# Rescheduling of the delta-rule tail and differential attention: new mix point, new PSUM bank order, expert work moved between slots, softmax normalisation deferred to the value product

A Trainium2 kernel in raw Bass, reviewed for correctness before it was run.

## The reference

~~~python
import math
import jax
import jax.numpy as jnp
from jax import lax
import numpy as np
D_MODEL = 1024
BATCH = 1
SEQ = 512
DEPTH = 2
MIX_WIDTH = D_MODEL
GDN_HEADS = 4
GDN_DK = D_MODEL // 8
GDN_DV = D_MODEL // 8
GDN_CONV = 4
GDN_CHUNK = 64
GDN_QK = GDN_HEADS * GDN_DK
GDN_V = GDN_HEADS * GDN_DV
SC_WIDTH = D_MODEL // 4
SC_CONV = 3
DIFF_HEADS = 4
DIFF_DV = D_MODEL // 16
DIFF_DQK = DIFF_DV // 2
DIFF_QK = DIFF_HEADS * 2 * DIFF_DQK
DIFF_V = DIFF_HEADS * DIFF_DV
ATTN_BLOCK = 128
REL_BUCKETS = 32
REL_MAX_DIST = 128
PEER_HEADS = 8
PEER_KEYS = 128
PEER_EXPERTS = PEER_KEYS * PEER_KEYS
PEER_TOPK = 16
PEER_DKEY = D_MODEL // 4
PEER_BLOCK = 128
EPS = 1e-6
IN_SPLITS = (GDN_QK, GDN_QK, GDN_V, GDN_V, GDN_HEADS, GDN_HEADS,
             SC_WIDTH, SC_WIDTH, SC_WIDTH,
             DIFF_QK, DIFF_QK, DIFF_V)
IN_WIDTH = 2 * GDN_QK + 2 * GDN_V + 2 * GDN_HEADS + 3 * SC_WIDTH + 2 * DIFF_QK + DIFF_V
kernel_name = 'hybrid_gdn_shortconv_diffattn_peer'
def rms_norm(x, gain):
    xf = x.astype(jnp.float32)
    y = xf * lax.rsqrt(jnp.mean(xf * xf, axis=-1, keepdims=True) + EPS)
    return (y * gain.astype(jnp.float32)).astype(x.dtype)
def l2_norm(x):
    xf = x.astype(jnp.float32)
    return (xf * lax.rsqrt(jnp.sum(xf * xf, axis=-1, keepdims=True) + EPS)).astype(x.dtype)
def causal_depthwise_conv(x, w):
    width, ch = w.shape
    return lax.conv_general_dilated(
        x, w[:, None, :].astype(x.dtype), window_strides=(1,), padding=[(width - 1, 0)],
        dimension_numbers=('NWC', 'WIO', 'NWC'), feature_group_count=ch)
def gated_delta_rule(q, k, v, g, beta):
    b, s, h, dk = q.shape
    dv = v.shape[-1]
    nc = s // GDN_CHUNK
    f32 = jnp.float32
    def chunks(t):
        t = t.reshape((b, nc, GDN_CHUNK, h) + t.shape[3:])
        return jnp.moveaxis(t, (1, 3), (0, 2))
    qc = chunks(q.astype(f32) * (dk ** -0.5))
    kc = chunks(k.astype(f32))
    vc = chunks(v.astype(f32))
    gc = jnp.cumsum(chunks(g.astype(f32)), axis=-1)
    bc = chunks(beta.astype(f32))
    idx = jnp.arange(GDN_CHUNK)
    tril = idx[:, None] >= idx[None, :]
    strict = idx[:, None] > idx[None, :]
    decay = jnp.exp(jnp.where(tril, gc[..., :, None] - gc[..., None, :], -jnp.inf))
    kb = kc * bc[..., None]
    vb = vc * bc[..., None]
    lower = jnp.where(strict, jnp.einsum('nbhid,nbhjd->nbhij', kb, kc) * decay, 0.0)
    eye = jnp.eye(GDN_CHUNK, dtype=f32)
    tmat = lax.linalg.triangular_solve(eye + lower, jnp.broadcast_to(eye, lower.shape),
                                       left_side=True, lower=True, unit_diagonal=True)
    u = jnp.einsum('nbhij,nbhjd->nbhid', tmat, vb)
    w = jnp.einsum('nbhij,nbhjd->nbhid', tmat, kb * jnp.exp(gc)[..., None])
    qk_intra = jnp.where(tril, jnp.einsum('nbhid,nbhjd->nbhij', qc, kc) * decay, 0.0)
    def step(state, inp):
        q_i, k_i, u_i, w_i, g_i, a_i = inp
        v_new = u_i - jnp.einsum('bhcd,bhde->bhce', w_i, state)
        o = (jnp.einsum('bhcd,bhde->bhce', q_i * jnp.exp(g_i)[..., None], state)
             + jnp.einsum('bhij,bhje->bhie', a_i, v_new))
        g_last = g_i[..., -1]
        state = (state * jnp.exp(g_last)[..., None, None]
                 + jnp.einsum('bhcd,bhce->bhde', k_i * jnp.exp(g_last[..., None] - g_i)[..., None], v_new))
        return state, o
    state0 = jnp.zeros((b, h, dk, dv), f32)
    _, o = lax.scan(step, state0, (qc, kc, u, w, gc, qk_intra))
    return jnp.moveaxis(o, (0, 2), (1, 3)).reshape(b, s, h, dv)
def gdn_mixer(q, k, v, z, b_logit, a_logit, conv_w, a_log, dt_bias, out_norm):
    bsz, s, _ = q.shape
    dt = q.dtype
    qkv = jax.nn.silu(causal_depthwise_conv(jnp.concatenate([q, k, v], axis=-1), conv_w))
    q, k, v = jnp.split(qkv, [GDN_QK, 2 * GDN_QK], axis=-1)
    q = l2_norm(q.reshape(bsz, s, GDN_HEADS, GDN_DK))
    k = l2_norm(k.reshape(bsz, s, GDN_HEADS, GDN_DK))
    v = v.reshape(bsz, s, GDN_HEADS, GDN_DV)
    beta = jax.nn.sigmoid(b_logit.astype(jnp.float32))
    g = -jnp.exp(a_log.astype(jnp.float32)) * jax.nn.softplus(a_logit.astype(jnp.float32) + dt_bias.astype(jnp.float32))
    o = gated_delta_rule(q, k, v, g, beta)
    o = rms_norm(o, out_norm) * jax.nn.silu(z.reshape(bsz, s, GDN_HEADS, GDN_DV).astype(jnp.float32))
    return o.reshape(bsz, s, GDN_V).astype(dt)
def short_conv_mixer(gate_b, gate_c, hx, conv_w):
    return gate_b * causal_depthwise_conv(gate_c * hx, conv_w)
def rel_bucket(rel):
    max_exact = REL_BUCKETS // 2
    n = jnp.maximum(rel, 0)
    large = max_exact + (jnp.log(jnp.maximum(n, max_exact).astype(jnp.float32) / max_exact)
                         / math.log(REL_MAX_DIST / max_exact) * (REL_BUCKETS - max_exact)).astype(jnp.int32)
    large = jnp.minimum(large, REL_BUCKETS - 1)
    return jnp.where(n < max_exact, n, large)
def diff_attention(q, k, v, q_gain, k_gain, lam_params, subln, rel_bias, lambda_init):
    bsz, s, _ = q.shape
    f32 = jnp.float32
    q = rms_norm(q.reshape(bsz, s, DIFF_HEADS, 2, DIFF_DQK), q_gain) * (DIFF_DQK ** -0.5)
    k = rms_norm(k.reshape(bsz, s, DIFF_HEADS, 2, DIFF_DQK), k_gain)
    v = v.reshape(bsz, s, DIFF_HEADS, DIFF_DV)
    lp = lam_params.astype(f32)
    lam = jnp.exp(jnp.sum(lp[0] * lp[1])) - jnp.exp(jnp.sum(lp[2] * lp[3])) + lambda_init
    nqb = s // ATTN_BLOCK
    qb = q.reshape(bsz, nqb, ATTN_BLOCK, DIFF_HEADS, 2, DIFF_DQK).transpose(1, 0, 3, 4, 2, 5)
    kt = k.transpose(0, 2, 3, 1, 4)
    vt = v.transpose(0, 2, 1, 3)
    k_pos = jnp.arange(s)
    def block(args):
        q_blk, i = args
        q_pos = i * ATTN_BLOCK + jnp.arange(ATTN_BLOCK)
        rel = q_pos[:, None] - k_pos[None, :]
        bias = jnp.moveaxis(rel_bias[rel_bucket(rel)], -1, 0).astype(f32)
        logits = jnp.einsum('bhmqd,bhmkd->bhmqk', q_blk, kt).astype(f32) + bias[None, :, None]
        logits = jnp.where(rel >= 0, logits, -jnp.inf)
        p = jax.nn.softmax(logits, axis=-1)
        attn = p[:, :, 0] - lam * p[:, :, 1]
        return jnp.einsum('bhqk,bhkd->bhqd', attn.astype(vt.dtype), vt)
    o = lax.map(block, (qb, jnp.arange(nqb)))
    o = o.transpose(1, 0, 3, 2, 4).reshape(bsz, s, DIFF_HEADS, DIFF_DV)
    o = rms_norm(o, subln) * (1.0 - lambda_init)
    return o.reshape(bsz, s, DIFF_V)
def peer_ffn(x, w_q, sub_keys, u_tab, v_tab):
    bsz, s, d = x.shape
    t = bsz * s
    xf = x.reshape(t, d)
    q = (xf @ w_q).reshape(t, PEER_HEADS, 2, PEER_DKEY // 2)
    scores = jnp.einsum('thpd,hpnd->thpn', q, sub_keys).astype(jnp.float32)
    s_top, i_top = lax.top_k(scores, PEER_TOPK)
    cand = (s_top[:, :, 0, :, None] + s_top[:, :, 1, None, :]).reshape(t, PEER_HEADS, PEER_TOPK * PEER_TOPK)
    cand_idx = (i_top[:, :, 0, :, None] * PEER_KEYS + i_top[:, :, 1, None, :]).reshape(t, PEER_HEADS, PEER_TOPK * PEER_TOPK)
    best, pos = lax.top_k(cand, PEER_TOPK)
    expert_idx = jnp.take_along_axis(cand_idx, pos, axis=-1)
    gates = jax.nn.softmax(best, axis=-1)
    nb = t // PEER_BLOCK
    def block(args):
        x_blk, idx_blk, g_blk = args
        hid = jax.nn.gelu(jnp.einsum('td,thkd->thk', x_blk, u_tab[idx_blk]), approximate=False)
        coef = (g_blk * hid.astype(jnp.float32)).astype(x_blk.dtype)
        return jnp.einsum('thk,thkd->td', coef, v_tab[idx_blk])
    out = lax.map(block, (xf.reshape(nb, PEER_BLOCK, d),
                          expert_idx.reshape(nb, PEER_BLOCK, PEER_HEADS, PEER_TOPK),
                          gates.reshape(nb, PEER_BLOCK, PEER_HEADS, PEER_TOPK)))
    return out.reshape(bsz, s, d)
def setup_inputs(seed: int = 0) -> dict:
    key = jax.random.key(seed)
    ks = jax.random.split(key, 20)
    f32 = jnp.float32
    def nrm(k, shape, scale):
        return jax.random.normal(k, shape, f32) * scale
    dt = jnp.exp(jax.random.uniform(ks[6], (DEPTH, GDN_HEADS), f32, math.log(1e-3), math.log(1e-1)))
    return {
        'x': nrm(ks[0], (BATCH, SEQ, D_MODEL), 1.0),
        'rel_bias': nrm(ks[1], (REL_BUCKETS, DIFF_HEADS), 0.5),
        'attn_norm': 1.0 + nrm(ks[2], (DEPTH, D_MODEL), 0.02),
        'w_in': nrm(ks[3], (DEPTH, D_MODEL, IN_WIDTH), D_MODEL ** -0.5),
        'gdn_conv': nrm(ks[4], (DEPTH, GDN_CONV, 2 * GDN_QK + GDN_V), GDN_CONV ** -0.5),
        'gdn_a_log': jnp.log(jax.random.uniform(ks[5], (DEPTH, GDN_HEADS), f32, 1.0, 16.0)),
        'gdn_dt_bias': dt + jnp.log(-jnp.expm1(-dt)),
        'gdn_out_norm': 1.0 + nrm(ks[7], (DEPTH, GDN_DV), 0.02),
        'sc_conv': nrm(ks[8], (DEPTH, SC_CONV, SC_WIDTH), SC_CONV ** -0.5),
        'diff_q_norm': 1.0 + nrm(ks[9], (DEPTH, DIFF_DQK), 0.02),
        'diff_k_norm': 1.0 + nrm(ks[10], (DEPTH, DIFF_DQK), 0.02),
        'diff_lambda': nrm(ks[11], (DEPTH, 4, DIFF_DQK), 0.1),
        'diff_subln': 1.0 + nrm(ks[12], (DEPTH, DIFF_DV), 0.02),
        'w_out': nrm(ks[13], (DEPTH, MIX_WIDTH, D_MODEL), MIX_WIDTH ** -0.5),
        'ffn_norm': 1.0 + nrm(ks[14], (DEPTH, D_MODEL), 0.02),
        'peer_wq': nrm(ks[15], (DEPTH, D_MODEL, PEER_HEADS * PEER_DKEY), D_MODEL ** -0.5),
        'peer_keys': nrm(ks[16], (DEPTH, PEER_HEADS, 2, PEER_KEYS, PEER_DKEY // 2), (PEER_DKEY // 2) ** -0.5),
        'peer_u': nrm(ks[17], (DEPTH, PEER_EXPERTS, D_MODEL), D_MODEL ** -0.5),
        'peer_v': nrm(ks[18], (DEPTH, PEER_EXPERTS, D_MODEL), 0.25),
    }
def reference(x, rel_bias, attn_norm, w_in, gdn_conv, gdn_a_log, gdn_dt_bias, gdn_out_norm,
              sc_conv, diff_q_norm, diff_k_norm, diff_lambda, diff_subln, w_out, ffn_norm,
              peer_wq, peer_keys, peer_u, peer_v):
    offsets = np.cumsum(IN_SPLITS)[:-1].tolist()
    h = x
    for l in range(DEPTH):
        lambda_init = 0.8 - 0.6 * math.exp(-0.3 * l)
        n = rms_norm(h, attn_norm[l])
        proj = n @ w_in[l]
        gq, gk, gv, gz, gb, ga, sb, sc, sh, dq, dk, dv = jnp.split(proj, offsets, axis=-1)
        y_gdn = gdn_mixer(gq, gk, gv, gz, gb, ga, gdn_conv[l], gdn_a_log[l], gdn_dt_bias[l], gdn_out_norm[l])
        y_sc = short_conv_mixer(sb, sc, sh, sc_conv[l])
        y_diff = diff_attention(dq, dk, dv, diff_q_norm[l], diff_k_norm[l], diff_lambda[l],
                                diff_subln[l], rel_bias, lambda_init)
        mixed = jnp.concatenate([y_gdn.astype(h.dtype), y_sc.astype(h.dtype), y_diff.astype(h.dtype)], axis=-1)
        h = h + mixed @ w_out[l]
        h = h + peer_ffn(rms_norm(h, ffn_norm[l]), peer_wq[l], peer_keys[l], peer_u[l], peer_v[l])
    return h
_drawn_inputs = setup_inputs
def setup_inputs(seed=0):
    import zlib
    import numpy as np
    out = dict(_drawn_inputs(seed))
    spreads = {}
    factors = {'gdn_out_norm': 3.085, 'diff_q_norm': 3.234, 'diff_k_norm': 3.213, 'diff_subln': 3.407}
    for name, (base, spread) in spreads.items():
        noise = np.random.default_rng([zlib.crc32(name.encode()), seed]).standard_normal(out[name].shape)
        drawn = base * np.exp(spread * noise) if base else spread * noise
        out[name] = jnp.asarray(drawn.astype(out[name].dtype))
    for name, factor in factors.items():
        out[name] = (out[name] * factor).astype(out[name].dtype)
    return out
~~~

## The kernel before

This version passed the check below.

Parts that the change does not touch are left out, as marked.

~~~python
import math
from contextlib import ExitStack
import concourse.bass as bass
import numpy as np
from concourse import mybir
P = 128
D = 1024
SEQ = 512
DEPTH = 2
TILES = SEQ // P
PAIRS = DEPTH * TILES
KC = D // P
EPS = 1e-6
GH = 4
TAPS = 4
SC_TAPS = 3
IN_W = 3592
C_Z, C_B, C_A, C_SC, C_DQ, C_DV = 1536, 2048, 2052, 2056, 2824, 3336
BLK = IN_W // 8
BUCKETS = 32
MASK_ROW = BUCKETS
ROWS_OH = 64
MASKED = -1e30
GW = 1024
STRIP = 896
EXPERTS = 16384
TOPK = 16
PH = 8
K = PH * TOPK
UNIT = 4
HALF = K // 2
NV = HALF // UNIT
EARLY = 4
SLOTS = 16
LEVELS = 7
WSLOTS = 4
W_ITEMS = 28
PG, PA, P_CW, P_SW, P_ON, P_QG, P_SUB, P_NA, P_DT, P_LAM, P_OFF = 0, 1024, 1032, 1080, 1086, 1214, 1278, 1342, 1346, 1350, 1351
P_W = 1352
PROJ = {"solo": (["nT0", "nT1"] + [f"pj{b}" for b in range(4)], [f"pj{b}" for b in range(4, 8)]),
        "lead": (["nT0", "nT1", "kT0", "kT1"] + [f"{n}{b}" for b in range(4) for n in ("pj", "pk")], [f"{n}{b}" for b in range(4, 8) for n in ("pj", "pk")]),
        "follow": ([], [])}
MIXERS = (["sT0", "sT1", "gcum", "grow"]
          + ["cN0", "cN1", "cN2", "qhT", "khT", "kbT", "kk", "qk", "qgT", "X0"]
          + [f"{n}{m}" for m in range(1, LEVELS - 1) for n in ("X", "D", "DT")] + ["dT", "X6", "DT6"]
          + ["wT", "vn", "oo", "sn", "lg00", "lg01", "yT"]
          + [n for h in range(1, 4) for n in (f"lg{h}0", f"lg{h}1", f"aT{h-1}", f"pv{h-1}")] + ["aT3", "pv3", "zT"]
          + ["op0", "op1", "mT0", "mT1"] + [f"wq{i}" for i in range(4)] + [f"qT{i}" for i in range(4)] + [f"sc{i}" for i in range(4)])
SELECT = "sc:G r0:V r1:V r2:CV r3:V r5:V r9:V r11:V r13:V r15:V r17:V r20:V r21:V"
PLAN = {
    "first": "n0:LVVVVVVVVVVVVUUUUUU pj0:UUUU pj1:UUUU pj2:UUUU pj3:UUUU xT:UUU pj4:UUU pj5:UUU pj6:UUU pj7:UUU conv:UUU cN:UUU kbT:UUU X0:UUU "
            "L1:UUUU L2:UUUU L3:UUUU L4:UUUU L5:UUUG L6:CSUU vn:UU sn:UVV y:V at1:UUUUUV at2:UUUUUV at3:UUUUUV pv3:UUUUUV op0:UUUUUUUUH op1:UUUUUV nm:UU "
            "wq0:UUUUU wq1:UUUUU wq2:UUUUU wq3:UUUUU " + SELECT,
    "lead": "n0:L n1:UUUUUUUU pj0:UUUUUUU pj1:UUUUUUUV pj2:UUUUUUU pj3:UUUUUUUV xT:U pj4:UUUU pj5:UUUUV pj6:UUUUV pj7:UUUUUUUUU conv:V "
            "cN:UV kbT:UV X0:V L1:UUUV L2:UV L3:UV L4:UGV L5:U L6:UUS vn:UUUUUC sn:HV y:V at1:UUUUUV at2:UUUUUV at3:UUUUUV pv3:UUUUU op0:UUUUUUUU op1:UUUUUV nm:U "
            "wq0:UUUUUU wq1:UUUUUV wq2:UUUUU wq3:UUUUV " + SELECT,
    "follow": "n0:LUUUUUUV pj0:UUUU pj1:UUUU pj2:UUUU pj3:UUUU xT:UUV pj4:UU pj5:UUV pj6:UU pj7:UUV conv:UUV cN:UUV kbT:UUV "
              "X0:UUV L1:UUUV L2:UU L3:UUV L4:UU L5:UUV L6:UUU vn:UUUUUUU sn:UUUV y:GSH at1:CUUUU at2:UUUUUVV at3:UUUUUVV pv3:UUUUUVV op0:UUUUUUUUUV op1:UUUUUU nm:UU "
              "wq0:UUUUUUU wq1:UUUUUUU wq2:UUUUUUU wq3:UUUUUUUV " + SELECT,
    None: "end:L" + "UUUUUV" * 12 + "UUUUGUUUUSHUUUUC" + "UUUUV" * 14 + "GVVC" + "V" * NV}
def sequence(plan, first=False):
    out, row, n = [], 0, dict.fromkeys("ULHGCS", 0)
    n["V"] = EARLY
    for part in plan.split():
        where, kinds = part.split(":")
        for kind in kinds:
            if not (first and kind == "V" and n["V"] < NV):
                out.append((where, kind, n[kind], row))
                row += {"U": 1, "V": UNIT}.get(kind, 0)
            n[kind] += 1
    assert n["U"] == K and n["V"] in (2 * NV + EARLY, 3 * NV) and [n[k] for k in "LHGCS"] == [1, 1, 2, 2, 1] and row % SLOTS == 0
    return out
def rows_of(seq):
    return [(kind, n) for _, kind, n, _ in seq for _ in range({"U": 1, "V": UNIT}.get(kind, 0))]
ORDER = {**{m: sequence(PLAN[m]) for m in PLAN}, "first": sequence(PLAN["first"], True), "solo": []}
LAST = rows_of(ORDER["first"])[-SLOTS:]
assert all(rows_of(ORDER[m])[-SLOTS:] == LAST for m in ("lead", "follow"))
QUARTER = P // UNIT
WBUFS = 4
AHEAD = 2
BANKS = 4
TAIL_PRODUCTS = {**{f"op{b}": 16 + 2 * b for b in range(2)}, **{f"wq{b}": 20 + 2 * b for b in range(4)}}
PRODUCTS = {"solo": {**{f"pj{b}": 2 * b for b in range(8)}, **TAIL_PRODUCTS, **{f"pk{b}": W_ITEMS + 2 * b for b in range(8)}}, "lead": {**{f"pk{b}": 2 * b for b in range(8)}, **TAIL_PRODUCTS},
            "follow": TAIL_PRODUCTS}
FIRST_ITEM = {"solo": 0, "lead": 0, "follow": 16}
BANK, FULL = {}, {}
# ... lines 87 to 90 left out
def build(nc, x, rel_bias, attn_norm, w_in, gdn_conv, gdn_a_log, gdn_dt_bias, gdn_out_norm, sc_conv, diff_q_norm,
# ... lines 92 to 94 left out
    ALU = mybir.AluOpType
    ACT = mybir.ActivationFunctionType
    AX = mybir.AxisListType.X
    ctx = ExitStack()
    with ctx:
        def sb(name, cols, dt=f32):
            return ctx.enter_context(nc.sbuf_tensor(name, [P, cols], dt))
        def sem(name):
            return ctx.enter_context(nc.semaphore(name))
# ... lines 104 to 110 left out
        proj, projB = sb("proj", IN_W), sb("projB", IN_W)
        par = sb("par", P_W)
        state = sb("state", GH * P)
        strip = sb("strip", 4 * STRIP)
# ... lines 115 to 130 left out
        work = [ctx.enter_context(nc.psum_tensor(f"work{b}", [P, 512], f32)) for b in range(BANKS)]
        accs = ctx.enter_context(nc.psum_tensor("accs", [P, D], f32))
        n2U = ctx.enter_context(nc.psum_tensor("n2U", [P, D], f32))
# ... lines 134 to 148 left out
        S = Turn([{n: sem(f"{n}_{p}") for n in late_names} for p in range(2)], {n: sem(n) for n in step_names})
        full = Turn([[sem(f"bank_full{b}_{p}") for b in range(BANKS)] for p in range(2)])
        free = Turn([[sem(f"bank_free{b}_{p}") for b in range(BANKS)] for p in range(2)])
        TURN = {"solo": 0, "lead": 0, "follow": 1, None: 0}
        def turn(a, first):
            cur[0] = 1 if first else TURN[a]
        def stale():
            p = 1 - cur[0]
            return list(S.always.values()) + list(S.sets[p].values()) + full.sets[p] + free.sets[p]
        row_in = [sem(f"row{r}") for r in range(SLOTS)]
        usedU, usedV, idx_ready, idxR_ready, blocks_ready = sem("usedU"), sem("usedV"), sem("idx_ready"), sem("idxR_ready"), sem("blocks_ready")
# ... lines 160 to 177 left out
        conv_x, conv_y, sT, xs, tapv = ar[:, 0:1572], ar[:, 1572:3108], ar[:, 3108:3876], ar[:, 3876:4136], ar[:, 4136:5672]
        sq, kb, qhT, khT, kbT, qgT = ar[:, 0:1024], ar[:, 1024:1536], ar[:, 1536:2048], ar[:, 2048:2560], ar[:, 2560:3072], ar[:, 3072:3584]
        et, lt, xm, mxa = ar[:, 3584:4096], ar[:, 4096:4608], ar[:, 4608:5120], ar[:, 5120:5632]
        mxb, tm = ar[:, 0:512], ar[:, 512:1024]
# ... lines 182 to 239 left out
        def _(sp):
            h3, x3 = hbuf[:].rearrange("p (t d) -> p t d", t=TILES), x[0].rearrange("(t p) d -> p t d", p=P)
            sp.dma_start(h3[:, 0:1], x3[:, 0:1]).then_inc(pro_load, 16)
            sp.dma_start(par[:, PA:PA + KC], attn_norm[0].rearrange("(k p) -> p k", p=P), allow_slow_non_contiguous=True).then_inc(pro_gain, 16)
            sp.dma_start(bucket_of[0:ROWS_OH], bucket_onehot).then_inc(pro_bias, 16)
            sp.dma_start(bias_of[0:BUCKETS], rel_bias).then_inc(pro_bias, 16)
# ... lines 246 to 288 left out
        def _(pool):
# ... lines 290 to 338 left out
            def gather(table, idx, row):
                s = row % SLOTS
                nc.gpsimd.indirect_dma_start(ring[:, s * D:(s + 1) * D], None, table, bass.IndirectOffsetOnAxis(ap=idx, axis=0)).then_inc(row_in[s], 16)
            def step(t, a, gathered, first=False):
                if not gathered:
# ... lines 344 to 362 left out
        def _(act):
            now = [0]
            def filled(name):
# ... lines 366 to 370 left out
                return work[b]
            def empty(name, dst, cols, scale=None, src=None):
                w = filled(name)
                s = w[:, 0:cols] if src is None else src(w)
                kw = {} if scale is None else {"scale": scale}
                nc.scalar.activation(dst, s, ACT.Copy, **kw).then_inc(free[BANK[mode[0]][name][0]], 1)
            def got(name, dst):
                empty(name, dst, 512)
            def got_normed(name, dst, i):
                w = filled(name)
                for k in range(4):
                    ins = nc.scalar.activation(dst[:, P * k:P * k + P], w[:, P * k:P * k + P], ACT.Copy, scale=par[:, PA + 4 * i + k:PA + 4 * i + k + 1])
                ins.then_inc(free[BANK[mode[0]][name][0]], 1)
            roots = [0]
            def root(n):
                roots[0] += 1
                act.wait_ge(S["var_ready"], roots[0])
                nc.scalar.activation(sd[:, 0:n], var[:, 0:n], ACT.Sqrt).then_inc(S["sd_ready"], 1)
            def coef_blocks(t, first, q):
# ... lines 390 to 393 left out
                for r in range(UNIT):
                    d, kk = UNIT * (q % WBUFS) + r, UNIT * unit_of(q) + r
                    nc.scalar.activation(wv[:, d * QUARTER:(d + 1) * QUARTER], stack[:], ACT.Copy, scale=coefR[:, kk:kk + 1]).then_inc(blocks_ready, 1)
            def blocks_to(t, first, q):
                for i in range(q if q % NV == 0 else q + AHEAD, min(q + AHEAD, q // NV * NV + NV - 1) + 1):
                    coef_blocks(t, first, i)
            def stage_a(j, mix, u, first):
# ... lines 401 to 404 left out
                if not follow:
                    act.wait_ge(S["h_copied"], 1)
                    nc.scalar.activation(proj[:, 1024:2048], proj[:, 0:1024], ACT.Square, accum_out=ssq[:, 0:1]).then_inc(S["ssq_ready"], 1)
                    root(1)
                mix("n1")
                if lead:
                    act.wait_ge(S["h_copied"], 2)
                    nc.scalar.activation(proj[:, 2048:3072], n2A[:], ACT.Square, accum_out=ssq[:, 0:1]).then_inc(S["ssq_ready"], 1)
                    root(1)
                if not follow:
                    for i in range(2):
# ... lines 416 to 419 left out
                def proj_out(b):
                    mix(f"pj{b}")
                    if follow:
                        return
                    empty(f"pj{b}", proj[:, b * BLK:(b + 1) * BLK], BLK)
                    if lead:
                        empty(f"pk{b}", projB[:, b * BLK:(b + 1) * BLK], BLK)
                for b in range(4):
                    proj_out(b)
                for i in range(3):
                    empty(f"xT{i}", v3(conv_x, 12, 131)[:, 4 * i:4 * i + 4, 3:131], 512, src=lambda w: v3(w[:], 4, P))
                mix("xT")
                proj_out(4)
# ... lines 433 to 443 left out
                got("sT0", sT[:, 0:512])
                empty("sT1", sT[:, 512:768], 256)
                mix("conv")
                empty("gcum", small[:, 84:92], 8)
                act.wait_ge(S["gc_ready"], 1)
                nc.scalar.activation(eg, gc, ACT.Exp).then_inc(S["eg_ready"], 1)
# ... lines 450 to 453 left out
                for i in range(3):
                    got(f"cN{i}", proj[:, 512 * i:512 * i + 512])
                mix("cN")
                root(8)
                mix("kbT")
                got("qhT", qhT)
                got("khT", khT)
                got("kbT", kbT)
                got("qgT", qgT)
                mix("X0")
                for m in range(1, LEVELS):
                    mix(f"L{m}")
                    if m == 3:
                        root(16)
                    if m == LEVELS - 1:
                        w = filled("dT")
                        jj = j % TILES
                        nc.scalar.activation(qTa, w[:, 0:256], ACT.Copy)
                        kdst = v3(keyT[:], 2, SEQ)[:, :, bass.ds(jj * P, P)]
                        nc.scalar.activation(kdst, v3(w[:, 256:512], 2, P), ACT.Copy).then_inc(free[BANK[mode[0]]["dT"][0]], 1)
                        nc.scalar.activation(vcache[:, bass.ds(jj * 256, 256)], raw()[:, C_DV:C_DV + 256], ACT.Copy).then_inc(S["kv_stored"], 1)
                    got(f"X{m}", xm)
                empty("wT", nwT, 512, scale=-1.0)
                got("vn", vnew)
                got("oo", osb)
                mix("vn")
                mix("sn")
                root(4)
                if not u:
                    act.wait_ge(pro_strip, 64)
                for h in range(4):
                    o = h * STRIP + 384
                    jj = j % TILES
                    nc.scalar.activation(win[:, 512 * h:512 * h + 512], strip[:, bass.ds(o - 128 * jj, 512)], ACT.Copy).then_inc(S["window_ready"], 1)
                got("yT", nT[:, 0:512])
                mix("y")
                for h in range(4):
                    for m in range(2):
                        act.wait_ge(S["lg_ready"], 2 * h + m + 1)
                        o = ((h % 2) * 2 + m) * 512
                        nc.scalar.activation(lgs[:, o:o + 512], lgs[:, o:o + 512], ACT.Exp, bias=lneg[:, 2 * h + m:2 * h + m + 1],
                                             accum_out=lsum[:, 2 * h + m:2 * h + m + 1]).then_inc(S["exp_ready"], 1)
                    if h:
                        mix(f"at{h}")
                        got(f"aT{h-1}", aTs[:, 512 * ((h - 1) % 2):512 * ((h - 1) % 2) + 512])
                        empty(f"pv{h-1}", od[:, 64 * (h - 1):64 * h], 64)
                got("aT3", aTs[:, 512:1024])
                empty("pv3", od[:, 192:256], 64)
                mix("pv3")
                root(4)
                empty("zT", nT[:, 768:1024], 256)
                mix("op0")
                mix("op1")
                act.wait_ge(S["lg_ready"], 8)
                if not u:
                    act.wait_ge(pro_scr, 16 * 7)
                act.dma_start(keysT, keys_scr[bass.ds(layer(j), 1)].rearrange("o p n -> p (o n)")).then_inc(S["keys_loaded"], 16)
                mix("nm")
                act.wait_ge(S["h_copied"], {"solo": 2, "lead": 3, "follow": 1}[mode[0]])
                nc.scalar.activation(junk, n2A[:], ACT.Square, accum_out=ssq[:, 0:1]).then_inc(S["ssq_ready"], 1)
                root(1)
                for i in range(2):
                    got(f"mT{i}", nT[:, 512 * i:512 * i + 512])
                if solo:
                    act.wait_ge(pro_rest, 16)
                    nc.scalar.activation(projB[:, 0:D], hbuf[:, D:2 * D], ACT.Square, accum_out=ssq[:, 0:1]).then_inc(S["ssq_ready"], 1)
                    root(1)
                    act.wait_ge(S["normed"], 3)
                for i in range(4):
# ... lines 523 to 531 left out
                def second_out(blocks):
                    for b in blocks:
                        if solo:
                            empty(f"pk{b}", projB[:, b * BLK:(b + 1) * BLK], BLK)
                if solo:
                    for i in range(2):
                        got_normed(f"kT{i}", nT[:, 512 * i:512 * i + 512], i)
                if follow and not first:
                    act.wait_ge(S["normed"], 1)
                    act.dma_start(par[:], par_scr[1:2].rearrange("o p n -> p (o n)")).then_inc(S["par_loaded"], 16)
                for c in range(2):
                    for i in range(8):
# ... lines 544 to 590 left out
            def prepare(name):
                if name == "pj2":
                    exps()
                if name == "conv":
                    strips_out()
                if name in ("at1", "at2"):
                    keys_back(4 * int(name[2]) - 4)
            act.drain().then_inc(act_end, 1)
# ... lines 599 to 622 left out
        def _(pe):
# ... lines 624 to 670 left out
            def stage_a(j, mix):
# ... lines 672 to 708 left out
                for i in range(3):
                    flip(f"cN{i}", blocks(conv_y[:, 512 * i:512 * i + 512], 4))
                mix("cN")
                pe.wait_ge(S["qk_scaled"], 1)
                flip("qhT", blocks(qn, 4))
                flip("khT", blocks(kn, 4))
                pe.wait_ge(S["kb_ready"], 1)
                flip("kbT", blocks(kb, 4))
                mix("kbT")
                for n in ("qhT", "khT", "kbT"):
                    out_of(n)
                heads("kk", [(khT[:, h * P:(h + 1) * P], kbT[:, h * P:(h + 1) * P]) for h in range(GH)])
                heads("qk", [(khT[:, h * P:(h + 1) * P], qhT[:, h * P:(h + 1) * P]) for h in range(GH)])
                pe.wait_ge(S["qg_ready"], 1)
                flip("qgT", blocks(qn, 4))
                pe.wait_ge(S["mx_ready"], 1)
                heads("X0", [(mxa[:, h * P:(h + 1) * P], ident[:]) for h in range(GH)])
                mix("X0")
                for m in range(1, LEVELS):
                    mx = (mxa, mxb)[m % 2]
# ... lines 729 to 731 left out
                    pe.wait_ge(S["mx_ready"], m + 1)
                    out_of(f"D{m-1}" if m > 1 else "X0")
                    heads(f"X{m}", [(mx[:, h * P:(h + 1) * P], tm[:, h * P:(h + 1) * P]) for h in range(GH)])
                    mix(f"L{m}")
                    out_of(f"X{m}")
                    if m == 1:
                        pe.wait_ge(S["TT_ready"], 1)
                    else:
                        out_of(f"DT{m-1}")
                    if m < LEVELS - 1:
                        heads(f"D{m}", [(ttm[:, h * P:(h + 1) * P], xm[:, h * P:(h + 1) * P]) for h in range(GH)])
                    heads(f"DT{m}", [(xm[:, h * P:(h + 1) * P], ttm[:, h * P:(h + 1) * P]) for h in range(GH)])
                out_of(f"DT{LEVELS-1}")
                pe.wait_ge(S["kd_ready"], 1)
                heads("wT", [(kb[:, h * P:(h + 1) * P], ttm[:, h * P:(h + 1) * P]) for h in range(GH)])
                out_of("wT")
                out_of("qgT")
                w = fill("vn")
                for h in range(GH):
                    s = slice(h * P, (h + 1) * P)
                    nc.tensor.matmul(w[:, s], ttm[:, s], vb[:, s], start=True, stop=False)
                    ins = nc.tensor.matmul(w[:, s], nwT[:, s], state[:, s], start=False, stop=True)
                filled("vn", ins)
                mix("vn")
                out_of("vn")
                pe.wait_ge(S["at_ready"], 1)
                w = fill("oo")
                for h in range(GH):
                    s = slice(h * P, (h + 1) * P)
                    nc.tensor.matmul(w[:, s], qgT[:, s], state[:, s], start=True, stop=False)
                    ins = nc.tensor.matmul(w[:, s], et[:, s], vnew[:, s], start=False, stop=True)
                filled("oo", ins)
                heads("sn", [(kn[:, h * P:(h + 1) * P], vnew[:, h * P:(h + 1) * P]) for h in range(GH)])
                mix("sn")
                out_of("dT")
                pe.wait_ge(S["kv_stored"], 1)
                def logits(h):
                    for m in range(2):
                        name = f"lg{h}{m}"
                        w = fill(name)
                        b, o = h // 2, 32 * (2 * (h % 2) + m)
                        filled(name, nc.tensor.matmul(w[:], qTa[o:o + 32, b * P:(b + 1) * P], keyT[o:o + 32, b * SEQ:(b + 1) * SEQ], start=True, stop=True))
                def values(h):
                    pe.wait_ge(S["attn_ready"], h + 1)
                    lg = lgs[:, (h % 2) * 1024:(h % 2) * 1024 + 512]
                    flip(f"aT{h}", blocks(lg, 4))
                    out_of(f"aT{h}")
                    w = fill(f"pv{h}")
                    for kt in range(TILES):
                        ins = nc.tensor.matmul(w[:, 0:64], aTs[:, 512 * (h % 2) + kt * P:512 * (h % 2) + (kt + 1) * P],
                                               vcache[:, kt * 256 + 64 * h:kt * 256 + 64 * h + 64], start=(kt == 0), stop=(kt == 3))
                    filled(f"pv{h}", ins)
                logits(0)
                pe.wait_ge(S["y_ready"], 1)
                flip("yT", blocks(osb, 4))
                mix("y")
                for h in range(1, 4):
                    logits(h)
                    mix(f"at{h}")
                    values(h - 1)
                values(3)
                mix("pv3")
                pe.wait_ge(S["yd_ready"], 1)
                flip("zT", blocks(od, 2))
                out_of("yT")
                out_of("zT")
                pe.wait_ge(S["ysc_ready"], 1)
                for i in range(2):
                    product(j, (f"op{i}",), 16 + 2 * i, 512)
                    mix(f"op{i}")
                mix("nm")
                pe.wait_ge(S["normed"], {"solo": 2, "lead": 3, "follow": 1}[mode[0]])
                for i in range(2):
                    flip(f"mT{i}", blocks(n2A[:, 512 * i:512 * i + 512], 4))
                for i in range(2):
                    out_of(f"mT{i}")
# ... lines 808 to 856 left out
            def prepare(name):
                if name == "pj2":
                    tap_columns()
                if name == "conv":
                    bias_strips()
                if name in ("at1", "at2"):
                    key_columns(4 * int(name[2]) - 4)
            pe.wait_ge(pro_pool, 2)
# ... lines 865 to 885 left out
        def _(dve):
            count = {}
            V = nc.vector
            def link(ins, signal="dve_chain"):
# ... lines 890 to 893 left out
                dve.wait_ge(*signal)
            def filled(name, j=None):
                b, o = BANK[mode[0]][name]
                if name in PRODUCTS[mode[0]]:
# ... lines 898 to 904 left out
            roots = [0]
            def root(n, width):
                V.tensor_scalar(var[:, 0:n], ssq[:, 0:n], 1.0 / width, EPS, ALU.mult, ALU.add).then_inc(S["var_ready"], 1)
                roots[0] += 1
# ... lines 909 to 937 left out
            def stage_a(j, mix, u, first):
# ... lines 939 to 943 left out
                V.tensor_copy(ccur, cut(carry, 1, j))
                V.tensor_copy(coff, par[:, P_OFF:P_OFF + 1])
                x3, y3, t3 = v3(conv_x, 12, 131), v3(conv_y, 12, P), v3(tapv, 12, P)
                link(V.tensor_copy(x3[:, :, 0:3], v3(hist[:], 12, 3)))
                if not follow:
                    dve.wait_ge(S["ssq_ready"], 1)
                    root(1, D)
                    V.tensor_scalar(proj[:, 0:1024], proj[:, 0:1024], rstd[:, 0:1], None, ALU.mult).then_inc(S["normed"], 1)
                if lead:
                    link(V.tensor_copy(n2A[:], cut(hbuf, D, (j + 1) % TILES)), "h_copied")
                    dve.wait_ge(S["ssq_ready"], 2)
                    root(1, D)
                    V.tensor_scalar(n2A[:], n2A[:], rstd[:, 0:1], None, ALU.mult).then_inc(S["normed"], 1)
                mix("n1")
                for b in range(4):
                    mix(f"pj{b}")
                for i in range(3):
                    emptied(f"xT{i}")
                cw = v3(par[:, P_CW:P_CW + 48], 12, TAPS)
                def tap(t):
                    link(V.tensor_tensor(t3, x3[:, :, t:t + P], rep(cw[:, :, t], 2, P), ALU.mult))
# ... lines 965 to 969 left out
                if not follow:
                    emptied("pj4")
                link(V.tensor_tensor(xa, raw()[:, C_A:C_A + 4], par[:, P_DT:P_DT + 4], ALU.add))
                link(V.tensor_scalar(ga1, xa, -1.0, None, ALU.mult))
                link(V.tensor_tensor(ga1, ga1, xa, ALU.min), "gate_arg")
                tap(2)
                mix("pj5")
                dve.wait_ge(S["gate_exp"], 1)
                link(V.tensor_scalar(ga1, ga1, 1.0, None, ALU.add), "gate_arg")
                tap(3)
                mix("pj6")
                dve.wait_ge(S["gate_ln"], 1)
                link(V.scalar_tensor_tensor(out=g, in0=xa, scalar=0.0, in1=ga2, op0=ALU.max, op1=ALU.add))
                link(V.tensor_tensor(g, g, par[:, P_NA:P_NA + 4], ALU.mult), "g_ready")
                link(V.tensor_copy(v3(gbc, 4, P), rep(g, 2, P)), "g_ready")
                link(V.tensor_scalar(v3(hist[:], 12, 3), x3[:, :, P:P + 3], ccur, None, ALU.mult))
                mix("pj7")
                emptied("sT0")
                emptied("sT1")
                s3, sw = v3(xs, 2, P + 2), v3(par[:, P_SW:P_SW + 6], 2, SC_TAPS)
                ya, yb = v3(tapv[:, 0:256], 2, P), v3(tapv[:, 256:512], 2, P)
                link(V.tensor_copy(s3[:, :, 0:2], v3(shist[:], 2, 2)))
# ... lines 992 to 996 left out
                link(V.tensor_tensor(nT[:, 512:768], tapv[:, 0:256], sT[:, 0:256], ALU.mult), "ysc_ready")
                link(V.tensor_scalar(v3(shist[:], 2, 2), s3[:, :, P:P + 2], ccur, None, ALU.mult))
                mix("conv")
                emptied("gcum")
                link(V.tensor_tensor(gdif, gl, gc, ALU.subtract), "gc_ready")
                w, fr = filled("grow")
                link(V.tensor_tensor(v3(et, 4, P), v3(w[:], 4, P), rep(gc, 2, P), ALU.subtract), fr)
                link(V.tensor_scalar(et, et, 0.0, None, ALU.min), "et_arg")
                mix("cN")
                emptied("cN0")
                emptied("cN1")
                qk = proj[:, 0:1024]
                squares(sq, qk, 8, P)
                root(8, 1.0)
                link(V.tensor_scalar(rstd[:, 0:4], rstd[:, 0:4], P ** -0.5, None, ALU.mult))
                link(V.tensor_tensor(v3(qk, 8, P), v3(qk, 8, P), rep(rstd[:, 0:8], 2, P), ALU.mult), "qk_scaled")
                dve.wait_ge(S["gb_sig"], 1)
                link(V.tensor_tensor(v3(kb, 4, P), v3(kn, 4, P), rep(beta, 2, P), ALU.mult), "kb_ready")
                emptied("cN2")
                link(V.tensor_tensor(v3(vb, 4, P), v3(vb, 4, P), rep(beta, 2, P), ALU.mult))
                mix("kbT")
                dve.wait_ge(S["eg_ready"], 3)
                filled("qhT")
                link(V.tensor_tensor(v3(qn, 4, P), v3(qn, 4, P), rep(eg, 2, P), ALU.mult), "qg_ready")
                filled("kbT")
                link(V.tensor_tensor(v3(kb, 4, P), v3(kb, 4, P), rep(eg, 2, P), ALU.mult))
                link(V.tensor_tensor(v3(kn, 4, P), v3(kn, 4, P), rep(ed, 2, P), ALU.mult), "kd_ready")
# ... lines 1024 to 1033 left out
                level(1)
                mix("X0")
                w, fr = filled("X0")
                link(V.tensor_tensor(v3(tm, 4, P), rep(ident[:], 1, 4), v3(w[:], 4, P), ALU.subtract), fr)
                filled("qgT")
                link(V.tensor_tensor(v3(ttm, 4, P), rep(ident[:], 1, 4), v3(mxa, 4, P), ALU.subtract), "TT_ready")
                dqk = raw()[:, C_DQ:C_DQ + 512]
                for m in range(1, LEVELS):
                    if m + 1 < LEVELS:
                        level(m + 1)
                    mix(f"L{m}")
                    if m == 2:
                        squares(dsq, dqk, 16, 32)
                    if m == 3:
                        root(16, 32)
                        link(V.tensor_tensor(v3(dqk, 16, 32), v3(dqk, 16, 32), rep(rstd[:, 0:16], 2, 32), ALU.mult))
                        d4 = dqk.rearrange("p (a b c) -> p a b c", a=2, b=8)
                        link(V.tensor_tensor(d4, d4, rep(v3(par[:, P_QG:P_QG + 64], 2, 32), 2, 8), ALU.mult), "dqk_ready")
                    if m < LEVELS - 1:
                        w, fr = filled(f"D{m}")
                        link(V.tensor_tensor(tm, tm, w[:], ALU.subtract), fr)
                    w, fr = filled(f"DT{m}")
                    link(V.tensor_tensor(ttm, ttm, w[:], ALU.subtract), fr)
                mix("vn")
                w, fr = filled("sn")
                link(V.tensor_tensor(v3(state[:], 4, P), v3(state[:], 4, P), rep(egl, 2, P), ALU.mult))
                link(V.tensor_tensor(state[:], state[:], w[:], ALU.add), fr)
                link(V.tensor_scalar(state[:], state[:], ccur, None, ALU.mult))
                mix("sn")
                emptied("oo")
                squares(dsq, osb, 4, P)
                root(4, P)
                link(V.tensor_tensor(v3(osb, 4, P), v3(osb, 4, P), rep(rstd[:, 0:4], 2, P), ALU.mult))
                link(V.tensor_tensor(v3(osb, 4, P), v3(osb, 4, P), rep(par[:, P_ON:P_ON + P], 1, 4), ALU.mult))
                dve.wait_ge(S["z_silu"], 1)
                link(V.tensor_tensor(osb, osb, raw()[:, C_Z:C_Z + 512], ALU.mult), "y_ready")
                mix("y")
                def logits(h):
                    dve.wait_ge(S["window_ready"], 4)
                    if h >= 2:
                        filled(f"aT{h-2}")
                    for m in range(2):
                        w, fr = filled(f"lg{h}{m}")
                        i = 2 * h + m
                        o = ((h % 2) * 2 + m) * 512
                        link(V.tensor_tensor_reduce(out=lgs[:, o:o + 512], in0=w[:], in1=win[:, 512 * h:512 * h + 512], scale=1.0, scalar=-3e38,
                                                    op0=ALU.add, op1=ALU.max, accum_out=lmax[:, i:i + 1]), fr)
                        link(V.tensor_scalar(lneg[:, i:i + 1], lmax[:, i:i + 1], -1.0, None, ALU.mult), "lg_ready")
                def attend(h):
                    dve.wait_ge(S["exp_ready"], 2 * h + 2)
                    o = (h % 2) * 1024
                    link(V.reciprocal(lrec[:, 2 * h:2 * h + 2], lsum[:, 2 * h:2 * h + 2]))
                    link(V.tensor_scalar(lcoef[:, h:h + 1], lrec[:, 2 * h + 1:2 * h + 2], par[:, P_LAM:P_LAM + 1], None, ALU.mult))
                    link(V.tensor_scalar(lgs[:, o:o + 512], lgs[:, o:o + 512], lrec[:, 2 * h:2 * h + 1], None, ALU.mult))
                    link(V.scalar_tensor_tensor(out=lgs[:, o:o + 512], in0=lgs[:, o + 512:o + 1024], scalar=lcoef[:, h:h + 1], in1=lgs[:, o:o + 512],
                                                op0=ALU.mult, op1=ALU.add), "attn_ready")
                logits(0)
                for h in range(1, 4):
                    logits(h)
                    mix(f"at{h}")
                    attend(h - 1)
                attend(3)
                mix("pv3")
                for h in range(4):
                    emptied(f"pv{h}")
                squares(odsq, od, 4, 64)
                root(4, 64)
                link(V.tensor_tensor(v3(od, 4, 64), v3(od, 4, 64), rep(rstd[:, 0:4], 2, 64), ALU.mult))
                link(V.tensor_tensor(v3(od, 4, 64), v3(od, 4, 64), rep(par[:, P_SUB:P_SUB + 64], 1, 4), ALU.mult), "yd_ready")
                for i in range(2):
                    mix(f"op{i}")
# ... lines 1105 to 1107 left out
                link(V.tensor_copy(n2A[:], cut(hbuf, D, jj)), "h_copied")
                mix("nm")
                dve.wait_ge(S["ssq_ready"], {"solo": 2, "lead": 3, "follow": 1}[mode[0]])
                root(1, D)
                link(V.scalar_tensor_tensor(out=n2A[:], in0=n2A[:], scalar=rstd[:, 0:1], in1=par[:, PG:PG + D],
                                            op0=ALU.mult, op1=ALU.mult), "normed")
                if mode[0] == "solo":
                    dve.wait_ge(S["ssq_ready"], 3)
                    root(1, D)
                    V.tensor_scalar(second, hbuf[:, D:2 * D], rstd[:, 0:1], None, ALU.mult).then_inc(S["normed"], 1)
                for i in range(4):
                    mix(f"wq{i}")
# ... lines 1120 to 1122 left out
            def select(c, mix):
# ... lines 1124 to 1144 left out
                for half, e in ((0, ea), (1, eb)):
                    if half == 0:
                        link(V.tensor_scalar(px, ps, 4, None, ALU.logical_shift_right))
                    else:
                        link(V.tensor_scalar(px, ps, 15, None, ALU.bitwise_and))
                    link(V.tensor_copy(pf, px))
                    link(V.tensor_tensor(v3(oh, HALF, TOPK), rep(pf, 2, TOPK), rep(iota16[:], 1, HALF), ALU.is_equal))
# ... lines 1152 to 1154 left out
                link(V.scalar_tensor_tensor(out=ea, in0=ea, scalar=float(P), in1=eb, op0=ALU.mult, op1=ALU.add))
                V.tensor_scalar(part(idxU[:], HALF), ea, coff, None, ALU.add).then_inc(idx_ready, 1)
                dve.wait_ge(S["gates_exp"], c + 1)
                link(V.tensor_reduce(gs, b3, AX, ALU.add))
# ... lines 1159 to 1176 left out
            def step(t, a, gathered, first=False):
# ... lines 1178 to 1181 left out
                def mix(name):
                    if not gathered and name == "n1":
                        prepare()
                    if not gathered and name == "nm":
                        dve.wait_ge(pro_ffn, 32)
                        dve.wait_ge(pro_rest, 16)
# ... lines 1188 to 1257 left out
_INS = ["x", "rel_bias", "attn_norm", "w_in", "gdn_conv", "gdn_a_log", "gdn_dt_bias", "gdn_out_norm", "sc_conv", "diff_q_norm",
# ... lines 1259 to 1270 left out
def kernel(**inputs):
# ... lines 1272 to 1277 left out
    for name in _INS + ["bucket_onehot"]:
        a = _np.ascontiguousarray(inputs[name] if name in inputs else _bucket_onehot())
        arrays[f"in_{name}"] = a
        args.append(nc.dram_tensor(f"in_{name}", a.shape, _mybir.dt.from_np(a.dtype), kind="ExternalInput").ap())
    args.append(nc.dram_tensor("out_0", (1, SEQ, D), _mybir.dt.float32, kind="ExternalOutput").ap())
    args.append(nc.dram_tensor("strip_scr", (4, P, GW), _mybir.dt.float32).ap())
    args.append(nc.dram_tensor("keys_scr", (DEPTH, P, 2048), _mybir.dt.float32).ap())
    args.append(nc.dram_tensor("par_scr", (DEPTH, P, P_W), _mybir.dt.float32).ap())
    args.append(nc.dram_tensor("proj_scr", (P, IN_W), _mybir.dt.float32).ap())
# ... lines 1287 to 1290 left out
~~~

## The change

The change tightens the stretch from the delta-rule output through differential attention. The tensor engine issues the next heads' logits before it waits on the current head's values, and `MIXERS` is reordered so that banks are handed out in the new order. The first softmax's reciprocal is no longer applied across a 512-wide row. It is folded into `lcoef` through `lsum` and into the scale of the `pv` evacuation, which removes one wide VectorE pass per head. A new `wT` mix point and revised `PLAN` strings start the expert value products earlier, move `H` to `op0`, and let ScalarE take its square root before the `sn` work.

~~~diff
--- before.py
+++ after.py
@@ -42,21 +42,21 @@
         "follow": ([], [])}
 MIXERS = (["sT0", "sT1", "gcum", "grow"]
           + ["cN0", "cN1", "cN2", "qhT", "khT", "kbT", "kk", "qk", "qgT", "X0"]
           + [f"{n}{m}" for m in range(1, LEVELS - 1) for n in ("X", "D", "DT")] + ["dT", "X6", "DT6"]
-          + ["wT", "vn", "oo", "sn", "lg00", "lg01", "yT"]
-          + [n for h in range(1, 4) for n in (f"lg{h}0", f"lg{h}1", f"aT{h-1}", f"pv{h-1}")] + ["aT3", "pv3", "zT"]
+          + ["wT", "vn", "oo", "sn", "lg00", "lg01", "yT", "lg10", "lg11"]
+          + [n for h in range(2) for n in (f"aT{h}", f"lg{h+2}0", f"lg{h+2}1", f"pv{h}")] + ["aT2", "pv2", "aT3", "pv3", "zT"]
           + ["op0", "op1", "mT0", "mT1"] + [f"wq{i}" for i in range(4)] + [f"qT{i}" for i in range(4)] + [f"sc{i}" for i in range(4)])
 SELECT = "sc:G r0:V r1:V r2:CV r3:V r5:V r9:V r11:V r13:V r15:V r17:V r20:V r21:V"
 PLAN = {
     "first": "n0:LVVVVVVVVVVVVUUUUUU pj0:UUUU pj1:UUUU pj2:UUUU pj3:UUUU xT:UUU pj4:UUU pj5:UUU pj6:UUU pj7:UUU conv:UUU cN:UUU kbT:UUU X0:UUU "
-            "L1:UUUU L2:UUUU L3:UUUU L4:UUUU L5:UUUG L6:CSUU vn:UU sn:UVV y:V at1:UUUUUV at2:UUUUUV at3:UUUUUV pv3:UUUUUV op0:UUUUUUUUH op1:UUUUUV nm:UU "
+            "L1:UUUU L2:UUUU L3:UUUU L4:UUUU L5:UUUG L6:SUU wT:C vn:UUV sn:UV y:V at1:UUUUUV at2:UUUUUV at3:UUUUUV pv3:UUUUUV op0:UUUUUUUUH op1:UUUUUV nm:UU "
             "wq0:UUUUU wq1:UUUUU wq2:UUUUU wq3:UUUUU " + SELECT,
     "lead": "n0:L n1:UUUUUUUU pj0:UUUUUUU pj1:UUUUUUUV pj2:UUUUUUU pj3:UUUUUUUV xT:U pj4:UUUU pj5:UUUUV pj6:UUUUV pj7:UUUUUUUUU conv:V "
-            "cN:UV kbT:UV X0:V L1:UUUV L2:UV L3:UV L4:UGV L5:U L6:UUS vn:UUUUUC sn:HV y:V at1:UUUUUV at2:UUUUUV at3:UUUUUV pv3:UUUUU op0:UUUUUUUU op1:UUUUUV nm:U "
+            "cN:UV kbT:UV X0:V L1:UUUV L2:UV L3:UV L4:UGV L5:U L6:UUS wT:C vn:UUUUUV sn:V y:V at1:UUUUUV at2:UUUUUV at3:UUUUU pv3:UUUUU op0:UUUUUUUUH op1:UUUUUV nm:U "
             "wq0:UUUUUU wq1:UUUUUV wq2:UUUUU wq3:UUUUV " + SELECT,
     "follow": "n0:LUUUUUUV pj0:UUUU pj1:UUUU pj2:UUUU pj3:UUUU xT:UUV pj4:UU pj5:UUV pj6:UU pj7:UUV conv:UUV cN:UUV kbT:UUV "
-              "X0:UUV L1:UUUV L2:UU L3:UUV L4:UU L5:UUV L6:UUU vn:UUUUUUU sn:UUUV y:GSH at1:CUUUU at2:UUUUUVV at3:UUUUUVV pv3:UUUUUVV op0:UUUUUUUUUV op1:UUUUUU nm:UU "
+              "X0:UUV L1:UUUV L2:UU L3:UUV L4:UU L5:UUV L6:UUU vn:UUUUUUU sn:UUUV y:GSC at1:UUUUVV at2:UUUUUVV at3:UUUUUVV pv3:UUUUU op0:UUUUUUUUUHV op1:UUUUUU nm:UU "
               "wq0:UUUUUUU wq1:UUUUUUU wq2:UUUUUUU wq3:UUUUUUUV " + SELECT,
     None: "end:L" + "UUUUUV" * 12 + "UUUUGUUUUSHUUUUC" + "UUUUV" * 14 + "GVVC" + "V" * NV}
 def sequence(plan, first=False):
     out, row, n = [], 0, dict.fromkeys("ULHGCS", 0)
@@ -472,14 +472,15 @@
                         kdst = v3(keyT[:], 2, SEQ)[:, :, bass.ds(jj * P, P)]
                         nc.scalar.activation(kdst, v3(w[:, 256:512], 2, P), ACT.Copy).then_inc(free[BANK[mode[0]]["dT"][0]], 1)
                         nc.scalar.activation(vcache[:, bass.ds(jj * 256, 256)], raw()[:, C_DV:C_DV + 256], ACT.Copy).then_inc(S["kv_stored"], 1)
                     got(f"X{m}", xm)
+                mix("wT")
                 empty("wT", nwT, 512, scale=-1.0)
                 got("vn", vnew)
                 got("oo", osb)
                 mix("vn")
+                root(4)
                 mix("sn")
-                root(4)
                 if not u:
                     act.wait_ge(pro_strip, 64)
                 for h in range(4):
                     o = h * STRIP + 384
@@ -495,11 +496,11 @@
                                              accum_out=lsum[:, 2 * h + m:2 * h + m + 1]).then_inc(S["exp_ready"], 1)
                     if h:
                         mix(f"at{h}")
                         got(f"aT{h-1}", aTs[:, 512 * ((h - 1) % 2):512 * ((h - 1) % 2) + 512])
-                        empty(f"pv{h-1}", od[:, 64 * (h - 1):64 * h], 64)
+                        empty(f"pv{h-1}", od[:, 64 * (h - 1):64 * h], 64, scale=lrec[:, 2 * h - 2:2 * h - 1])
                 got("aT3", aTs[:, 512:1024])
-                empty("pv3", od[:, 192:256], 64)
+                empty("pv3", od[:, 192:256], 64, scale=lrec[:, 6:7])
                 mix("pv3")
                 root(4)
                 empty("zT", nT[:, 768:1024], 256)
                 mix("op0")
@@ -743,8 +744,9 @@
                     heads(f"DT{m}", [(xm[:, h * P:(h + 1) * P], ttm[:, h * P:(h + 1) * P]) for h in range(GH)])
                 out_of(f"DT{LEVELS-1}")
                 pe.wait_ge(S["kd_ready"], 1)
                 heads("wT", [(kb[:, h * P:(h + 1) * P], ttm[:, h * P:(h + 1) * P]) for h in range(GH)])
+                mix("wT")
                 out_of("wT")
                 out_of("qgT")
                 w = fill("vn")
                 for h in range(GH):
@@ -770,12 +772,13 @@
                         name = f"lg{h}{m}"
                         w = fill(name)
                         b, o = h // 2, 32 * (2 * (h % 2) + m)
                         filled(name, nc.tensor.matmul(w[:], qTa[o:o + 32, b * P:(b + 1) * P], keyT[o:o + 32, b * SEQ:(b + 1) * SEQ], start=True, stop=True))
-                def values(h):
+                def turned(h):
                     pe.wait_ge(S["attn_ready"], h + 1)
                     lg = lgs[:, (h % 2) * 1024:(h % 2) * 1024 + 512]
                     flip(f"aT{h}", blocks(lg, 4))
+                def values(h):
                     out_of(f"aT{h}")
                     w = fill(f"pv{h}")
                     for kt in range(TILES):
                         ins = nc.tensor.matmul(w[:, 0:64], aTs[:, 512 * (h % 2) + kt * P:512 * (h % 2) + (kt + 1) * P],
@@ -783,14 +786,17 @@
                     filled(f"pv{h}", ins)
                 logits(0)
                 pe.wait_ge(S["y_ready"], 1)
                 flip("yT", blocks(osb, 4))
+                logits(1)
                 mix("y")
-                for h in range(1, 4):
-                    logits(h)
-                    mix(f"at{h}")
-                    values(h - 1)
-                values(3)
+                for h in range(4):
+                    turned(h)
+                    if h < 2:
+                        logits(h + 2)
+                    if h < 3:
+                        mix(f"at{h+1}")
+                    values(h)
                 mix("pv3")
                 pe.wait_ge(S["yd_ready"], 1)
                 flip("zT", blocks(od, 2))
                 out_of("yT")
@@ -1053,8 +1059,9 @@
                         w, fr = filled(f"D{m}")
                         link(V.tensor_tensor(tm, tm, w[:], ALU.subtract), fr)
                     w, fr = filled(f"DT{m}")
                     link(V.tensor_tensor(ttm, ttm, w[:], ALU.subtract), fr)
+                mix("wT")
                 mix("vn")
                 w, fr = filled("sn")
                 link(V.tensor_tensor(v3(state[:], 4, P), v3(state[:], 4, P), rep(egl, 2, P), ALU.mult))
                 link(V.tensor_tensor(state[:], state[:], w[:], ALU.add), fr)
@@ -1082,10 +1089,9 @@
                 def attend(h):
                     dve.wait_ge(S["exp_ready"], 2 * h + 2)
                     o = (h % 2) * 1024
                     link(V.reciprocal(lrec[:, 2 * h:2 * h + 2], lsum[:, 2 * h:2 * h + 2]))
-                    link(V.tensor_scalar(lcoef[:, h:h + 1], lrec[:, 2 * h + 1:2 * h + 2], par[:, P_LAM:P_LAM + 1], None, ALU.mult))
-                    link(V.tensor_scalar(lgs[:, o:o + 512], lgs[:, o:o + 512], lrec[:, 2 * h:2 * h + 1], None, ALU.mult))
+                    link(V.tensor_scalar(lcoef[:, h:h + 1], lrec[:, 2 * h + 1:2 * h + 2], par[:, P_LAM:P_LAM + 1], lsum[:, 2 * h:2 * h + 1], ALU.mult, ALU.mult))
                     link(V.scalar_tensor_tensor(out=lgs[:, o:o + 512], in0=lgs[:, o + 512:o + 1024], scalar=lcoef[:, h:h + 1], in1=lgs[:, o:o + 512],
                                                 op0=ALU.mult, op1=ALU.add), "attn_ready")
                 logits(0)
                 for h in range(1, 4):
~~~

## The check

The check is the build for the chip, then a run in the instruction-level simulator with its race detector on. The run must end, and the outputs must be finite and agree with the reference within bounds. The ways it can end:

A. it passes
B. a data race: two accesses to the same memory (SBUF, PSUM or DRAM) that nothing orders, a PSUM bank conflict among them
C. a semaphore race: a wait that different increments can meet, or an increment or clear that is not ordered with a wait and can change what the wait sees
D. deadlock or hang: instructions wait on each other for ever, whether the build finds the cycle, the simulator stops, or the run times out
E. NaN or inf turns up in an output or on the way
F. wrong values: finite, but they differ from the reference by more than the check allows
G. a read of memory that was never written or still holds another tile's data, or an access out of bounds
H. the build refuses the kernel: no space, an operand or instruction that the hardware rules do not allow, or a check of the builder such as low-precision accumulation
I. the chip stops the program with an error

## The review, before the run

**Attention algebra.** The row becomes e0 + e1·(lrec1·P_LAM·lsum0), and `pv` is scaled by lrec0. That equals e0/l0 + P_LAM·e1/l1, as before. After the max is subtracted, each sum lies between 1 and 512, so nothing overflows. The `tensor_scalar` with two `[P,1]` scalars uses one dtype.

**`lrec` across engines.** VectorE writes it, and `link` orders that write before the instruction that raises `attn_ready`. PE waits for `attn_ready` before `aT{h}` and `pv{h}`, and ScalarE reads `lrec` only after `pv{h}` is full. The next write comes after `emptied("pv{h}")`. Safe.

**Bank order.** PE now issues lg00 lg01 yT lg10 lg11 aT0 lg20 lg21 pv0 aT1 lg30 lg31 pv1 aT2 pv2 aT3 pv3 zT, which is the new `MIXERS` order. Taking banks in rotation, with lg00 as 0:
- lg11 needs lg00 emptied, and VectorE's `logits(0)` does that.
- lg21 and pv0 need `logits(1)`.
- aT1 needs ScalarE's `got` of aT0.

None of these closes a cycle.

**`lgs` reuse.** `logits(h)` for h ≥ 2 still waits on `filled(f"aT{h-2}")`. Safe.

**Plan counts.**
- Each revised plan keeps 128 U and reaches V = 36.
- L, H, G, C and S keep their counts, and `SELECT` is untouched, so the asserts hold.
- S and C precede V16 in all three revised plans.
- H now follows V16. The drain code is not shown, so its staging buffer is a smaller doubt.

**ScalarE `root(4)` before `mix("sn")`.** It waits on VectorE, which has already passed its own `sn` mix. That mix now holds only U and V. The ring rows its U items need are freed by U items and V units from earlier mix points. Acceptable.

**V16 in `vn`, the least trustworthy place.** V numbering starts at `EARLY` = 4.
- In `lead`, the twelve V from pj1 to L4 are 4..15, so the V in `vn:UUUUUV` is V16.
- In `first`, the twelve V in n0 are 4..15 and are skipped, so the V in `vn:UUV` is again V16.
- In `follow`, V16 falls in `at1`.

ScalarE makes the `wv` blocks. `blocks_to` normally runs `AHEAD` = 2 units early. For `q % NV == 0` it starts at q itself, and the units before it stop at their group's end: V14 and V15 produce nothing. V16's blocks are therefore first made when ScalarE reaches V16.

Moving C to `wT` could rescue this only if C made those blocks. `SELECT` rules that out. Its V items are 24..35, and C sits at r2 before V26. Building blocks 32..34 there would need slot 0 of `WBUFS` = 4 ahead of block 28, which is made only at V26. The old version, which passed, could not have worked that way.

Now the two orders:
- PE: `filled("vn", ins)`, `mix("vn")`, `out_of("vn")`, then `fill("oo")`.
- ScalarE: `mix("wT")`, `empty("wT", ...)`, `got("vn", vnew)`, `got("oo", osb)`, `mix("vn")`.

PE's `mix("vn")` reaches V16's matmuls and needs `blocks_ready` for V16. ScalarE increments it only in its own `mix("vn")`, after `got("oo")`. That waits for the `oo` bank, which PE fills only after leaving `mix("vn")`.

PE waits for ScalarE and ScalarE waits for PE. The Trainium skill's PSUM page says matmuls start and complete in program order, so `oo` cannot pass the V16 matmuls.

The old plans had no V in `vn`. Their V16 was in `sn` or `at2`, where ScalarE's mix does not depend on later PE work. The first gathered step, `first`, already meets the cycle, and `lead` would meet it again. VectorE would then stop at `filled("sn")`.

The remaining doubt is the unshown ScalarE `step`, which might make V16's blocks somewhere earlier.

Chances: A 10%, B 3%, C 2%, D 78%, E 1%, F 3%, G 1%, H 1%, I 1%.

Forecast: D

## The result

The version deadlocked.

~~~text
DeadlockException: Deadlock detected!
simulate(): machine quiescent with 20 timeline(s) still parked — deadlock:
  core 0 I-13191: parked on SemWait { wait: SyncWait { sync_type: semaphore, id: 160, ant_name: Some("bank_full2_1"), wait_mode: sem_ge_imm, wait_value: Some(10), wait_reg: None }, receive_overhead_ns: 7 }
  core 0 I-13193: parked on DeviceAcquire { device: Engine { engine: DVE, component: WAIT_STAGE }, role: OTHER, parts: DeviceParts { mask: 65535, mode: 0 } }
  core 0 I-13195: parked on DeviceAcquire { device: Engine { engine: DVE, component: WAIT_STAGE }, role: OTHER, parts: DeviceParts { mask: 65535, mode: 0 } }
  core 0 I-13197: parked on DeviceAcquire { device: Engine { engine: DVE, component: WAIT_STAGE }, role: OTHER, parts: DeviceParts { mask: 65535, mode: 0 } }
  core 0 I-167: parked on SemWait { wait: SyncWait { sync_type: semaphore, id: 195, ant_name: Some("w_used"), wait_mode: sem_ge_imm, wait_value: Some(45), wait_reg: None }, receive_overhead_ns: 0 }
  core 0 I-6047: parked on SemWait { wait: SyncWait { sync_type: semaphore, id: 159, ant_name: Some("bank_full1_1"), wait_mode: sem_ge_imm, wait_value: Some(10), wait_reg: None }, receive_overhead_ns: 8 }
  core 0 I-6049: parked on DeviceAcquire { device: Engine { engine: Activation, component: WAIT_STAGE }, role: OTHER, parts: DeviceParts { mask: 65535, mode: 0 } }
  core 0 I-6050: parked on DeviceAcquire { device: Engine { engine: Activation, component: WAIT_STAGE }, role: OTHER, parts: DeviceParts { mask: 65535, mode: 0 } }
  core 0 I-6051: parked on DeviceAcquire { device: Engine { engine: Activation, component: WAIT_STAGE }, role: OTHER, parts: DeviceParts { mask: 65535, mode: 0 } }
  core 0 I-6052: parked on DeviceAcquire { device: Engine { engine: Activation, component: WAIT_STAGE }, role: OTHER, parts: DeviceParts { mask: 65535, mode: 0 } }
  core 0 I-6053: parked on DeviceAcquire { device: Engine { engine: Activation, component: WAIT_STAGE }, role: OTHER, parts: DeviceParts { mask: 65535, mode: 0 } }
  core 0 I-6054: parked on DeviceAcquire { device: Engine { engine: Activation, component: WAIT_STAGE }, role: OTHER, parts: DeviceParts { mask: 65535, mode: 0 } }
  core 0 I-6055: parked on DeviceAcquire { device: Engine { engine: Activation, component: WAIT_STAGE }, role: OTHER, parts: DeviceParts { mask: 65535, mode: 0 } }
  core 0 I-6056: parked on DeviceAcquire { device: Engine { engine: Activation, component: WAIT_STAGE }, role: OTHER, parts: DeviceParts { mask: 65535, mode: 0 } }
~~~

## The repair

A later version passed the same check. Against the failing version:

~~~diff
--- before.py
+++ after.py
@@ -470,20 +470,20 @@
                         jj = j % TILES
                         nc.scalar.activation(qTa, w[:, 0:256], ACT.Copy)
                         kdst = v3(keyT[:], 2, SEQ)[:, :, bass.ds(jj * P, P)]
                         nc.scalar.activation(kdst, v3(w[:, 256:512], 2, P), ACT.Copy).then_inc(free[BANK[mode[0]]["dT"][0]], 1)
                         nc.scalar.activation(vcache[:, bass.ds(jj * 256, 256)], raw()[:, C_DV:C_DV + 256], ACT.Copy).then_inc(S["kv_stored"], 1)
                     got(f"X{m}", xm)
                 mix("wT")
                 empty("wT", nwT, 512, scale=-1.0)
                 got("vn", vnew)
+                mix("vn")
                 got("oo", osb)
-                mix("vn")
                 root(4)
                 mix("sn")
                 if not u:
                     act.wait_ge(pro_strip, 64)
                 for h in range(4):
                     o = h * STRIP + 384
                     jj = j % TILES
                     nc.scalar.activation(win[:, 512 * h:512 * h + 512], strip[:, bass.ds(o - 128 * jj, 512)], ACT.Copy).then_inc(S["window_ready"], 1)
                 got("yT", nT[:, 0:512])
~~~

## Why

The fault is the new V in `vn` of the `first` and `lead` plans, set against a ScalarE order that the change left alone.

**Which unit it is.** `sequence` starts V at `EARLY` = 4. In `first`, the twelve V of `n0` are 4..15 and are skipped because `n["V"] < NV` (16). The V of `vn:UUV` is therefore V16. In `lead`, `vn:UUUUUV` also holds V16.

**Where its blocks are made.** `blocks_to` produces nothing for V14 and V15: both give an empty range, cut at the group's end. For q = 16 it starts at 16 itself. The printed code thus makes V16's blocks only when ScalarE reaches V16.

**Code order.**
- PE: `filled("vn", ins)`, `mix("vn")`, `out_of("vn")`, the `at_ready` wait, `fill("oo")`, `filled("oo", ins)`, `heads("sn", ...)`.
- ScalarE: `got("vn", vnew)`, `got("oo", osb)`, `mix("vn")`.

PE, inside its `mix("vn")`, waits for V16's blocks. ScalarE makes them in its own `mix("vn")`, but first stands at `got("oo", osb)`. That waits for a bank PE fills only after leaving `mix("vn")`. Neither can move.

**The message fits.** Suppose the banks rotate through the four, starting at `xT0` as for a following step, then `MIXERS`. Then `oo` is item 37 (from 0): bank 1, tenth use. `sn` is item 38: bank 2, tenth use. Those are the two bank waits shown: `bank_full1_1` at 10 with Activation instructions queued behind it, and `bank_full2_1` at 10 with DVE instructions behind it. VectorE has reached `filled("sn")` and is a bystander: PE fills `sn` after `oo`.

The suffix `_1` is the set that `first` and `follow` use. `follow` has no V in `vn`, so the step is `first`.

ScalarE waits in order, so it had passed `got("vn", vnew)`. PE is thus between filling `vn` and filling `oo`. On the same rotation, bank 1's previous user is `X6`, already copied out, so `fill("oo")` is free. That leaves `mix("vn")`, unless `at_ready` is missing, and its setter is not printed.

**Why the old plans ran.** V16 lay in `sn` (`first`, `lead`) or `at2` (`follow`). At `sn`, ScalarE has already emptied `oo`, and PE has filled `oo` and `sn` before its own mix.

**The repair.** It moves one ScalarE line: `mix("vn")` now precedes `got("oo", osb)`. ScalarE then waits for no bank later than `vn` before its mix, and PE fills `vn` before its own. It then makes the blocks, PE leaves the mix and fills `oo`, and `got("oo", osb)` follows. The edge is gone, so this is a cure and does not hide anything from the check. The rest of the change was kept: the bank order, the `lrec` scaling, the `turned`/`values` split, `mix("wT")` and the moved `root(4)`. None of it caused the stop.

**Not settled.** The message counts 20 parked timelines but prints 14, and no line names PE. PE's wait on `blocks_ready`, ScalarE's `step` and the bank assignment are in lines left out. The `w_used` wait at 45 is most likely a weight loader held up behind PE. That `lead` would stop in the same way was not run.

## On a chip

Yes, by the code: each engine would wait on a semaphore that, in the printed code, the other raises only after its own wait, so the kernel would never finish (not run on a chip). The Trainium skill's "Debugging Trainium Hangs" page lists an unsatisfiable set of semaphore waits as a cause of a hang, and such a run ends in a timeout.

## The review in hindsight

The review was right in letter and in cause. The deciding step was numbering the V units and finding that `vn` now holds V16, then reading `blocks_to` at the group boundary: "V14 and V15 produce nothing." Without that, the two-unit lead of `AHEAD` would have seemed to cover the new V.

It then set the two engines' orders side by side and saw that ScalarE's `mix("vn")` comes after `got("oo")`. It also tested whether C at `wT` could make the blocks, and used `SELECT` and `WBUFS` to rule that out. It named `first` as the step and `filled("sn")` as VectorE's stopping place, and both agree with the parked waits.

One small slip does not touch the forecast. "H now follows V16" reads as a change for all plans, but in `first` H stood in `op0`, after V16, before the change as well.

## What to carry to other kernels

When work that needs several engines is moved to another mix point, write each engine's order around that point and check that nothing an engine must wait for before the point is produced after it by another engine that itself waits at the point for the first engine's work there. Compare the position of the mix call in every engine, not only the plan string. Number the moved item: one at a group boundary may lose the lead that its neighbours have, as V16 did here. In a deadlock report, turn the waited semaphore count back into a bank use; that can place the parked engines even when the one in the middle is not listed.
